# Transformer block: stick-breaking attention, gated convolution, product-key experts

A Trainium2 kernel in raw Bass, and a series of changes to it. Each change is traced through the code, then its result is given.

The kernel processes 1024 rows in eight blocks of 128: norm, projections, stick-breaking attention over eight heads, a gated short convolution, the output product, a second norm and the ranking that picks 128 experts per row. Block 0 runs its front steps alone; afterwards one loop of 32 steps interleaves the front of block b with the expert sums of block b - 1. Sync streams 48 weight pieces per block through the four slots of `w_ring`, GpSimd gathers expert rows into `u_ring` and `v_ring`, PE multiplies into `acc`, `pz`, `pt` and `pm`, and the scalar and vector engines share the scratch buffers `ra`, `rb`, `rc` and `rd`. Semaphores carry every order between engines, and the vector engine orders most of its own dependent instructions through `own_v` with `step` and `settle`.

## The inputs

The reference program's inputs, by name, type and shape:

~~~text
x: float32 [1, 1024, 1024]
norm1_g: float32 [1, 1024]
w_in: float32 [1, 1024, 3072]
q_norm_g: float32 [1, 64]
k_norm_g: float32 [1, 64]
conv_w: float32 [1, 3, 512]
sb_out_g: float32 [1, 512]
conv_out_g: float32 [1, 512]
w_out: float32 [1, 1024, 1024]
norm2_g: float32 [1, 1024]
peer_w_q: float32 [1, 1024, 2048]
peer_sub_keys: float32 [1, 2, 128, 128]
peer_u: float32 [1, 16384, 1024]
peer_v: float32 [1, 16384, 1024]
~~~

## The kernel

This version passes the check below.

~~~python
from contextlib import ExitStack
import concourse.bass as bass
from concourse import mybir
F32 = mybir.dt.float32
BF16 = mybir.dt.bfloat16
U32 = mybir.dt.uint32
I32 = mybir.dt.int32
ALU = mybir.AluOpType
ACT = mybir.ActivationFunctionType
AX_X = mybir.AxisListType.X
P = 128
D = 1024
S = 1024
BLOCKS = S // P
KD = D // P
HEADS = 8
DH = 64
DSB = HEADS * DH
CH = DSB // P
SCALE = DH ** -0.5
PH = 8
TOPK = 16
NKEYS = 128
PICKS = PH * TOPK
GROUP = 4
GROUPS = PICKS // GROUP
U_SLOTS = 8
V_SLOTS = 16
W_SLOTS = 4
PIECES = 48
PIECE_Q, PIECE_K, PIECE_V, PIECE_XC, PIECE_C, PIECE_B, PIECE_OUT, PIECE_PEER = 0, 4, 8, 12, 16, 20, 24, 32
EPS = 1e-6
MASKED = -1e30
TAKEN = -3e38
MAGIC = float(0x5F3759DF)
S_NORM1 = 0
S_PROJ = 2
S_QK = 4
S_CONV = 5
S_HEAD = 6
S_SB = 15
S_OUT = 16
S_NORM2 = 18
S_PEER = 19
S_RANK = 21
S_JOIN = 25
S_LOOK = 27
S_LAST = 28
PIECES_AT = {**{S_PROJ + i: (4 * i, 4 * i + 4) for i in range(3)},
             **{S_CONV + i: (12 + 2 * i, 14 + 2 * i) for i in range(6)},
             **{S_OUT + i: (24 + 4 * i, 28 + 4 * i) for i in range(2)},
             **{S_PEER + i: (32 + 4 * i, 36 + 4 * i) for i in range(4)}}
C_G1, C_CONV, C_GCV, C_GSB, C_GQ, C_GK, C_END = 0, 8, 20, 24, 28, 29, 30
def build(nc, x, wstream, chan, keys, norm2_g, peer_u, peer_v, out):
    with ExitStack() as ctx:
        def sb(name, shape, dt=F32):
            return ctx.enter_context(nc.sbuf_tensor(name, shape, dt))
        def ps(name, shape):
            return ctx.enter_context(nc.psum_tensor(name, shape, F32))
        def sem(name):
            return ctx.enter_context(nc.semaphore(name))
        u_ring = sb("u_ring", [P, U_SLOTS, D])
        v_ring = sb("v_ring", [P, V_SLOTS, D])
        w_ring = sb("w_ring", [P, W_SLOTS, 1024])
        kT = sb("kT", [P, CH, S])
        vals_sb = sb("vals_sb", [P, BLOCKS, DSB])
        x_next = sb("x_next", [P, D])
        x_mix = sb("x_mix", [P, D])
        h_next = sb("h_next", [P, D])
        h_mix = sb("h_mix", [P, D])
        hT = sb("hT", [P, KD, P])
        g2_all = sb("g2_all", [P, D])
        ra = sb("ra", [P, S])
        rb = sb("rb", [P, S])
        rc = sb("rc", [P, S])
        rd = sb("rd", [P, S])
        band = sb("band", [P, S + 7 * P], BF16)
        qT = sb("qT", [P, CH, P])
        uT = sb("uT", [P, CH, P + 2])
        cvT = sb("cvT", [P, CH, P])
        sbT = sb("sbT", [P, CH, P])
        diag = sb("diag", [P, 2, GROUP, P])
        keysT = sb("keysT", [P, 2 * NKEYS])
        ident = sb("ident", [P, P])
        ones = sb("ones", [P, 1])
        chan_sb = sb("chan_sb", [P, C_END])
        iota_i = sb("iota_i", [P, TOPK], I32)
        iota_f = sb("iota_f", [P, TOPK])
        top_v = sb("top_v", [P, 2 * PH, TOPK])
        top_i = sb("top_i", [P, 2 * PH, TOPK], U32)
        sum_v = sb("sum_v", [P, PH, TOPK])
        sum_p = sb("sum_p", [P, PH, TOPK], U32)
        top_f = rd[:, 0:256].rearrange("p (c k) -> p c k", c=2 * PH)
        pos = rd[:, 256:512].bitcast(U32).rearrange("p (i k) -> p i k", i=2)
        pos_f = rd[:, 512:768].rearrange("p (i k) -> p i k", i=2)
        sel = rd[:, 768:1024].rearrange("p (i k) -> p i k", i=2)
        gate_e = sb("gate_e", [P, PH, TOPK])
        gate_next = sb("gate_next", [P, PH, TOPK])
        gate_mix = sb("gate_mix", [P, PICKS])
        den = sb("den", [P, PH])
        rden = sb("rden", [P, PH])
        idx_next = sb("idx_next", [P, PICKS], U32)
        idx_mix = sb("idx_mix", [P, PICKS], U32)
        idx_now = sb("idx_now", [P, 2, V_SLOTS], U32)
        ss = sb("ss", [P, 2 * HEADS])
        rs_a = sb("rs_a", [P, 2 * HEADS])
        rs_t = sb("rs_t", [P, 2 * HEADS])
        inv1 = sb("inv1", [P, 1])
        invqk = sb("invqk", [P, 2 * HEADS])
        ss2 = sb("ss2", [P, 2])
        inv2 = sb("inv2", [P, 2])
        invh = sb("invh", [P, 1])
        dots = sb("dots", [P, 2, GROUP])
        acts = sb("acts", [P, 2, GROUP])
        wgt = sb("wgt", [P, 2, GROUP])
        acc = ps("acc", [P, D])
        pz = ps("pz", [P, S])
        pt = ps("pt", [P, 1024])
        pm = ps("pm", [P, 1024])
        po = pm[:, 512:1024]
        consts_in = sem("consts_in")
        consts_set = sem("consts_set")
        iota_set = sem("iota_set")
        x_in = sem("x_in")
        residual_in = sem("residual_in")
        w_in = [sem(f"w_in{i}") for i in range(W_SLOTS)]
        piece_done = sem("piece_done")
        norm1 = sem("norm1")
        h_ready = sem("h_ready")
        h_turned = sem("h_turned")
        hT_ready = sem("hT_ready")
        qk_sq = sem("qk_sq")
        qk_norm = sem("qk_norm")
        v_kept = sem("v_kept")
        qk_turned = sem("qk_turned")
        qkT_ready = sem("qkT_ready")
        xc_kept = sem("xc_kept")
        u_ready = sem("u_ready")
        cv_raw = sem("cv_raw")
        cv_sq = sem("cv_sq")
        cvT_ready = sem("cvT_ready")
        cv_ss = sem("cv_ss")
        cv_ss_kept = sem("cv_ss_kept")
        z_psum = sem("z_psum")
        z_masked = sem("z_masked")
        beta_ready = sem("beta_ready")
        a_ready = sem("a_ready")
        a_turned = sem("a_turned")
        aT_ready = sem("aT_ready")
        av_done = sem("av_done")
        sb_kept = sem("sb_kept")
        sb_turned = sem("sb_turned")
        sbT_ready = sem("sbT_ready")
        h2_ready = sem("h2_ready")
        h2_turned = sem("h2_turned")
        h2T_ready = sem("h2T_ready")
        pq_ready = sem("pq_ready")
        s_psum = sem("s_psum")
        s_ready = sem("s_ready")
        s_ranked = sem("s_ranked")
        gate_arg = sem("gate_arg")
        gate_exp = sem("gate_exp")
        picks_ready = sem("picks_ready")
        idx_taken = sem("idx_taken")
        idx_slice = sem("idx_slice")
        h_mix_set = sem("h_mix_set")
        x_mix_set = sem("x_mix_set")
        u_in = [sem(f"u_in{i}") for i in range(U_SLOTS)]
        v_in = [sem(f"v_in{i}") for i in range(V_SLOTS)]
        dots_done = sem("dots_done")
        gelu_done = sem("gelu_done")
        wgt_ready = sem("wgt_ready")
        diag_ready = sem("diag_ready")
        group_done = sem("group_done")
        acc_free = sem("acc_free")
        x_mix_free = sem("x_mix_free")
        y_out = sem("y_out")
        passed = sem("passed")
        own_v = sem("own_v")
        def wait(eng, s, value):
            if not (isinstance(value, int) and value <= 0):
                eng.wait_ge(s, value)
        def apart(eng):
            eng.sem_inc(passed, 1)
        def keys_of(b):
            return P if isinstance(b, int) else S
        def grid(ap, n):
            return ap.rearrange("p (a b) -> p a b", a=n)
        def spread(ap, n):
            return ap.unsqueeze(2).to_broadcast([ap.shape[0], ap.shape[1], n])
        block = ctx.enter_context(nc.Block())
        @block.sync
        def _(sp):
            sp.dma_start(chan_sb[:], chan).then_inc(consts_in, 16)
            sp.dma_start(keysT[:], keys).then_inc(consts_in, 16)
            sp.dma_start(g2_all[:], norm2_g.to_broadcast([P, D])).then_inc(consts_in, 16)
            def loads(b):
                wait(sp, s_ranked, 4 * b)
                sp.dma_start(rb[:], x[bass.ds(b * P, P), :]).then_inc(x_in, 16)
                for j in range(PIECES):
                    if j == PIECE_OUT - W_SLOTS:
                        wait(sp, x_mix_set, b)
                        sp.dma_start(x_next[:], x[bass.ds(b * P, P), :]).then_inc(residual_in, 16)
                    wait(sp, piece_done, b * PIECES + j - W_SLOTS + 1)
                    sp.dma_start(w_ring[:, j % W_SLOTS, :], wstream[j]).then_inc(w_in[j % W_SLOTS], 16)
            def store(b):
                sp.wait_ge(acc_free, b + 2)
                sp.dma_start(out[bass.ds(b * P, P), :], x_mix[:]).then_inc(y_out, 16)
                sp.wait_ge(y_out, 16 * (b + 1))
                sp.sem_inc(x_mix_free, 1)
            sp.sem_inc(x_mix_free, 1)
            loads(0)
            with sp.Fori(1, BLOCKS) as b:
                loads(b)
                store(b - 1)
            store(BLOCKS - 1)
            sp.wait_ge(y_out, 16 * BLOCKS)
        @block.gpsimd
        def _(pool):
            nc.gpsimd.memset(ident[:], 0.0).then_inc(consts_set, 1)
            nc.gpsimd.memset(band[:], 0.0).then_inc(consts_set, 1)
            nc.gpsimd.iota(iota_i[:], [[1, TOPK]], base=0, channel_multiplier=0).then_inc(iota_set, 1)
            nc.gpsimd.memset(ones[:], 1.0).then_inc(consts_set, 1)
            pool.wait_ge(consts_set, 3)
            nc.gpsimd.affine_select(out=ident[:], in_=ident[:], compare_op=ALU.not_equal, fill=1.0, base=0,
                                    pattern=[[-1, P]], channel_multiplier=1).then_inc(consts_set, 1)
            nc.gpsimd.affine_select(out=band[:], in_=band[:], compare_op=ALU.is_gt, fill=MASKED,
                                    base=(BLOCKS - 1) * P, pattern=[[-1, S + 7 * P]],
                                    channel_multiplier=1).then_inc(consts_set, 1)
            def take(b):
                pool.wait_ge(picks_ready, b + 1)
                apart(pool)
                nc.gpsimd.tensor_copy(idx_mix[:], idx_next[:]).then_inc(idx_taken, 1)
                pool.wait_ge(idx_taken, b + 1)
                apart(pool)
            def two_rounds(b, m):
                for r in range(2):
                    first = m * 2 * V_SLOTS + r * V_SLOTS
                    nc.gpsimd.tensor_copy(idx_now[:, r, :], idx_mix[:, bass.ds(first, V_SLOTS)]).then_inc(idx_slice, 1)
                    pool.wait_ge(idx_slice, (b * (PICKS // V_SLOTS)) + 2 * m + r + 1)
                    apart(pool)
                    for g in range(V_SLOTS // GROUP):
                        n = b * GROUPS + (2 * m + r) * (V_SLOTS // GROUP) + g
                        wait(pool, dots_done, n + 1 - U_SLOTS // GROUP)
                        apart(pool)
                        for j in range(g * GROUP, (g + 1) * GROUP):
                            nc.gpsimd.indirect_dma_start(
                                out=u_ring[:, j % U_SLOTS, :], out_offset=None, in_=peer_u,
                                in_offset=bass.IndirectOffsetOnAxis(ap=idx_now[:, r, j:j + 1], axis=0),
                            ).then_inc(u_in[j % U_SLOTS], 16)
                        wait(pool, group_done, n + 1 - V_SLOTS // GROUP)
                        apart(pool)
                        for j in range(g * GROUP, (g + 1) * GROUP):
                            nc.gpsimd.indirect_dma_start(
                                out=v_ring[:, j, :], out_offset=None, in_=peer_v,
                                in_offset=bass.IndirectOffsetOnAxis(ap=idx_now[:, r, j:j + 1], axis=0),
                            ).then_inc(v_in[j], 16)
            rounds = PICKS // (2 * V_SLOTS)
            take(0)
            two_rounds(0, 0)
            with pool.Fori(1, rounds) as m:
                two_rounds(0, m)
            with pool.Fori(1, BLOCKS) as b:
                take(b)
                with pool.Fori(0, rounds) as m:
                    two_rounds(b, m)
        @block.tensor
        def _(pe):
            def piece(b, j):
                pe.wait_ge(w_in[j % W_SLOTS], 16 * (b * (PIECES // W_SLOTS) + j // W_SLOTS + 1))
                return w_ring[:, j % W_SLOTS, :]
            def product(b, j):
                w = piece(b, j)
                if j < PIECE_XC:
                    o = (pm[:, 0:512], pm[:, 512:1024], pz[:, 0:512])[j // 4]
                    terms = [(o, hT[:, k, :], w[:, (k % 2) * 512:(k % 2 + 1) * 512], k == 0, k == KD - 1)
                             for k in (2 * (j % 4), 2 * (j % 4) + 1)]
                elif PIECE_OUT <= j < PIECE_PEER:
                    o, half = (pm, pz)[(j - PIECE_OUT) // 4], (j % 4) // 2
                    src = (sbT, cvT)[half]
                    terms = [(o[:, half * 512:(half + 1) * 512], src[:, c, :],
                              w[:, (c % 2) * 512:(c % 2 + 1) * 512], c == 0, c == CH - 1)
                             for c in (2 * (j % 2), 2 * (j % 2) + 1)]
                else:
                    q = (j - PIECE_PEER) // 4
                    bank = 0 if j < PIECE_OUT else (q % 2) * 512
                    o = pm[:, bank + (j % 4) * P:bank + (j % 4 + 1) * P]
                    terms = [(o, w[:, k * P:(k + 1) * P], hT[:, k, :], k == 0, k == KD - 1) for k in range(KD)]
                for o, left, right, start, stop in terms:
                    mm = nc.tensor.matmul(o, left, right, start=start, stop=stop)
                mm.then_inc(piece_done, 1)
            def turn(dst, src, tiles):
                for t in range(tiles):
                    mm = nc.tensor.transpose(dst[:, t * P:(t + 1) * P], src[:, t * P:(t + 1) * P], ident[:])
                return mm
            def scores(b, i):
                if i == 0:
                    pe.wait_ge(v_kept, b + 1)
                    pe.wait_ge(qkT_ready, 2 * b + 2)
                wait(pe, z_masked, b * HEADS + i)
                r = DH * (i % 2)
                for o in range(0, keys_of(b), 512):
                    mm = nc.tensor.matmul(pz[:, o:min(o + 512, keys_of(b))], qT[r:r + DH, i // 2, :],
                                          kT[r:r + DH, i // 2, o:min(o + 512, keys_of(b))],
                                          start=True, stop=True)
                mm.then_inc(z_psum, 1)
            def values(b, h):
                pe.wait_ge(aT_ready, b * HEADS + h + 1)
                tiles = keys_of(b) // P
                for t in range(tiles):
                    mm = nc.tensor.matmul(po[:, h * DH:(h + 1) * DH], rd[:, t * P:(t + 1) * P],
                                          vals_sb[:, t, h * DH:(h + 1) * DH],
                                          start=(t == 0), stop=(t == tiles - 1))
                mm.then_inc(av_done, 1)
            def peer_scores(b, q):
                pe.wait_ge(pq_ready, 4 * b + q + 1)
                if q >= 2:
                    pe.wait_ge(s_ready, 4 * b + q - 1)
                o = (q % 2) * 512
                for c in range(4):
                    mm = nc.tensor.matmul(pz[:, o + c * P:o + (c + 1) * P], rd[:, o + c * P:o + (c + 1) * P],
                                          keysT[:, (c % 2) * NKEYS:(c % 2 + 1) * NKEYS],
                                          start=True, stop=True)
                mm.then_inc(s_psum, 1)
            def early(b, t):
                if t == S_QK + 1:
                    pe.wait_ge(qk_norm, 2 * b + 2)
                    turn(pt, rb, 8).then_inc(qk_turned, 1)
                if S_HEAD < t <= S_HEAD + HEADS:
                    h = t - S_HEAD - 1
                    pe.wait_ge(a_ready, b * HEADS + h + 1)
                    if h >= 1:
                        pe.wait_ge(aT_ready, b * HEADS + h)
                    turn(pt, rb, keys_of(b) // P).then_inc(a_turned, 1)
            def late(b, t):
                if t == S_NORM1 + 1:
                    pe.wait_ge(h_ready, b + 1)
                    wait(pe, h2T_ready, b)
                    turn(pt, ra, KD).then_inc(h_turned, 1)
                if S_HEAD < t <= S_HEAD + HEADS:
                    values(b, t - S_HEAD - 1)
                if S_HEAD - 1 <= t < S_HEAD - 1 + HEADS:
                    scores(b, t - S_HEAD + 1)
                if t == S_CONV + 6:
                    pe.wait_ge(cv_sq, b + 1)
                    for c in range(CH):
                        mm = nc.tensor.matmul(pm[:, 0:1], h_next[:, 512 + c * P:512 + (c + 1) * P], ones[:],
                                              start=(c == 0), stop=(c == CH - 1))
                    mm.then_inc(cv_ss, 1)
                if t == S_SB:
                    pe.wait_ge(sb_kept, b + 1)
                    turn(pt, rd, CH).then_inc(sb_turned, 1)
                if t == S_NORM2:
                    pe.wait_ge(h2_ready, b + 1)
                    turn(pt, h_next, KD).then_inc(h2_turned, 1)
                if t == S_PROJ:
                    pe.wait_ge(hT_ready, b + 1)
                    wait(pe, s_ready, b * 4)
                if t == S_CONV + 2:
                    pe.wait_ge(xc_kept, b + 1)
                if t == S_CONV + 4:
                    pe.wait_ge(u_ready, b + 1)
                if t == S_OUT:
                    pe.wait_ge(sbT_ready, b + 1)
                    pe.wait_ge(cvT_ready, b + 1)
                    pe.wait_ge(cv_ss_kept, b + 1)
                if t == S_PEER:
                    pe.wait_ge(h2T_ready, b + 1)
                for j in range(*PIECES_AT.get(t, (0, 0))):
                    if j in (PIECE_PEER + 8, PIECE_PEER + 12):
                        pe.wait_ge(pq_ready, 4 * b + (j - PIECE_PEER) // 4 - 1)
                    product(b, j)
                if S_PEER + 1 <= t < S_PEER + 5:
                    peer_scores(b, t - S_PEER - 1)
            def mix(b, n):
                pe.wait_ge(diag_ready, b * GROUPS + n + 1)
                if n == 0:
                    pe.wait_ge(acc_free, b + 1)
                for j in range(GROUP):
                    k = n * GROUP + j
                    pe.wait_ge(v_in[k % V_SLOTS], 16 * (b * (PICKS // V_SLOTS) + k // V_SLOTS + 1))
                    for half in range(2):
                        mm = nc.tensor.matmul(acc[:, half * 512:(half + 1) * 512], diag[:, n % 2, j, :],
                                              v_ring[:, k % V_SLOTS, half * 512:(half + 1) * 512],
                                              start=(k == 0), stop=(k == PICKS - 1))
                mm.then_inc(group_done, 1)
            pe.wait_ge(consts_in, 48)
            pe.wait_ge(consts_set, 5)
            for t in range(S_LAST + 1):
                early(0, t)
                late(0, t)
            with pe.Fori(1, BLOCKS) as b:
                for t in range(GROUPS):
                    early(b, t)
                    if t >= 1:
                        mix(b - 1, t - 1)
                    late(b, t)
                mix(b - 1, GROUPS - 1)
            for n in range(GROUPS):
                mix(BLOCKS - 1, n)
        @block.scalar
        def _(act):
            copy = ACT.Copy
            def front(b, t):
                if t == S_NORM1 + 1:
                    act.wait_ge(norm1, b + 1)
                    nc.scalar.activation(ra[:, 0:D], rb[:], copy, scale=inv1[:]).then_inc(h_ready, 1)
                if t == S_QK:
                    act.wait_ge(piece_done, b * PIECES + PIECE_K + 4)
                    for i in range(2):
                        nc.scalar.activation(rc[:, i * 512:(i + 1) * 512], pm[:, i * 512:(i + 1) * 512],
                                             ACT.Square).then_inc(qk_sq, 1)
                if t == S_QK + 1:
                    act.wait_ge(qk_turned, b + 1)
                    nc.scalar.activation(qT[:], grid(pt[:, 0:512], CH), copy,
                                         scale=chan_sb[:, C_GQ:C_GQ + 1]).then_inc(qkT_ready, 1)
                    nc.scalar.activation(kT[:, :, bass.ds(b * P, P)], grid(pt[:, 512:1024], CH), copy,
                                         scale=chan_sb[:, C_GK:C_GK + 1]).then_inc(qkT_ready, 1)
                    act.wait_ge(piece_done, b * PIECES + PIECE_V + 4)
                    nc.scalar.activation(vals_sb[:, bass.ds(b, 1), :], pz[:, 0:512].unsqueeze(1),
                                         copy).then_inc(v_kept, 1)
                if t == S_CONV + 2:
                    act.wait_ge(piece_done, b * PIECES + PIECE_XC + 4)
                    nc.scalar.activation(h_next[:, 0:512], pm[:, 0:512], copy).then_inc(xc_kept, 1)
                if t == S_CONV + 6:
                    act.wait_ge(cv_raw, b + 1)
                    nc.scalar.activation(h_next[:, 512:1024], h_next[:, 0:512], ACT.Square).then_inc(cv_sq, 1)
                if S_HEAD < t <= S_HEAD + HEADS:
                    h = t - S_HEAD - 1
                    act.wait_ge(a_turned, b * HEADS + h + 1)
                    wait(act, av_done, b * HEADS + h)
                    if h == 0:
                        wait(act, s_psum, 4 * b)
                    n = keys_of(b)
                    nc.scalar.activation(rd[:, 0:n], pt[:, 0:n], copy).then_inc(aT_ready, 1)
                if S_HEAD <= t < S_HEAD + HEADS:
                    i = t - S_HEAD
                    act.wait_ge(z_masked, b * HEADS + i + 1)
                    n = keys_of(b)
                    nc.scalar.activation(rb[:, 0:n], ra[:, 0:n], ACT.Sigmoid, scale=SCALE)
                    nc.scalar.activation(rc[:, 0:n], ra[:, 0:n], ACT.Sigmoid, scale=-SCALE).then_inc(beta_ready, 1)
                if t == S_SB:
                    act.wait_ge(av_done, (b + 1) * HEADS)
                    nc.scalar.activation(rd[:, 0:512], po, copy).then_inc(sb_kept, 1)
                if t == S_NORM2 + 1:
                    act.wait_ge(h2_turned, b + 1)
                    nc.scalar.activation(hT[:], grid(pt[:], KD), copy).then_inc(h2T_ready, 1)
                if S_RANK <= t < S_RANK + 4:
                    q, o = t - S_RANK, ((t - S_RANK) % 2) * 512
                    act.wait_ge(s_psum, 4 * b + q + 1)
                    if q >= 2:
                        act.wait_ge(s_ranked, 4 * b + q - 1)
                    nc.scalar.activation(rb[:, o:o + 512], pz[:, o:o + 512], copy).then_inc(s_ready, 1)
                if S_PEER + 1 <= t < S_PEER + 5:
                    q, o = t - S_PEER - 1, ((t - S_PEER - 1) % 2) * 512
                    act.wait_ge(piece_done, b * PIECES + PIECE_PEER + 4 * (q + 1))
                    if q == 0:
                        act.wait_ge(sb_turned, b + 1)
                    nc.scalar.activation(rd[:, o:o + 512], pm[:, o:o + 512], copy).then_inc(pq_ready, 1)
                if t == S_LOOK:
                    act.wait_ge(gate_arg, b + 1)
                    nc.scalar.activation(gate_e[:], gate_e[:], ACT.Exp).then_inc(gate_exp, 1)
            def diagonals(b, n):
                act.wait_ge(wgt_ready, b * GROUPS + n + 1)
                if n == 0:
                    act.wait_ge(acc_free, b + 1)
                else:
                    wait(act, group_done, b * GROUPS + n - 1)
                for j in range(GROUP):
                    a = nc.scalar.activation(diag[:, n % 2, j, :], ident[:], copy, scale=wgt[:, n % 2, j:j + 1])
                a.then_inc(diag_ready, 1)
            def gelu(b, n):
                act.wait_ge(dots_done, b * GROUPS + n + 1)
                nc.scalar.activation(acts[:, n % 2, :], dots[:, n % 2, :], ACT.Gelu).then_inc(gelu_done, 1)
            def take_h(b):
                act.wait_ge(picks_ready, b + 1)
                nc.scalar.activation(h_mix[:], h_next[:], copy).then_inc(h_mix_set, 1)
            def take_gates(b):
                nc.scalar.activation(gate_mix[:], gate_next[:].rearrange("p h k -> p (h k)"),
                                     copy).then_inc(h_mix_set, 1)
            def take_residual(b):
                act.wait_ge(x_mix_free, b + 1)
                nc.scalar.activation(x_mix[:], x_next[:], copy).then_inc(x_mix_set, 1)
            act.wait_ge(consts_in, 48)
            act.wait_ge(consts_set, 5)
            for t in range(S_LAST + 1):
                front(0, t)
            take_h(0)
            take_gates(0)
            with act.Fori(1, BLOCKS) as b:
                for t in range(GROUPS):
                    if t >= 1:
                        diagonals(b - 1, t - 1)
                    front(b, t)
                    gelu(b - 1, t)
                    if t == 1:
                        take_residual(b - 1)
                take_h(b)
                diagonals(b - 1, GROUPS - 1)
                take_gates(b)
            for n in range(GROUPS):
                if n >= 1:
                    diagonals(BLOCKS - 1, n - 1)
                gelu(BLOCKS - 1, n)
                if n == 1:
                    take_residual(BLOCKS - 1)
            diagonals(BLOCKS - 1, GROUPS - 1)
        @block.vector
        def _(dve):
            V = nc.vector
            count = {"here": 0, "front": 0}
            def step(ins):
                ins.then_inc(own_v, 1)
                count["here"] += 1
            def settle(b):
                dve.wait_ge(own_v, b * count["front"] + count["here"])
            def inverse_root(b, o, sums, n, scale, done=None):
                a, t = rs_a[:, 0:n], rs_t[:, 0:n]
                step(V.tensor_scalar(a, sums, scale, EPS, ALU.mult, ALU.add))
                settle(b)
                step(V.tensor_scalar(o.bitcast(I32), a.bitcast(I32), 1, None, ALU.logical_shift_right))
                settle(b)
                step(V.tensor_scalar(o.bitcast(I32), o.bitcast(I32), -1.0, MAGIC, ALU.mult, ALU.add))
                settle(b)
                for i in range(4):
                    step(V.tensor_tensor(t, o, o, ALU.mult))
                    settle(b)
                    step(V.scalar_tensor_tensor(t, t, -0.5, a, ALU.mult, ALU.mult))
                    settle(b)
                    last = V.scalar_tensor_tensor(o, t, 1.5, o, ALU.add, ALU.mult)
                    if i == 3 and done is not None:
                        last.then_inc(done, 1)
                    else:
                        step(last)
                        settle(b)
            def square_sum(b, src, junk, o):
                step(V.tensor_tensor_reduce(junk, src, src, 1.0, 0.0, ALU.mult, ALU.add, o))
            def mask(b, i):
                dve.wait_ge(z_psum, b * HEADS + i + 1)
                if i >= 1:
                    dve.wait_ge(a_ready, b * HEADS + i)
                apart(dve)
                n = keys_of(b)
                V.tensor_tensor(ra[:, 0:n], pz[:, 0:n], band[:, bass.ds((BLOCKS - 1 - b) * P, n)],
                                ALU.add).then_inc(z_masked, 1)
            def stick(b, i):
                n = keys_of(b)
                dve.wait_ge(beta_ready, b * HEADS + i + 1)
                step(V.tensor_tensor_scan(ra[:, 0:n][:, ::-1], rc[:, 0:n][:, ::-1], rc[:, 0:n][:, ::-1], 1.0,
                                          ALU.mult, ALU.bypass))
                settle(b)
                V.tensor_tensor(rb[:, 0:n - 1], rb[:, 0:n - 1], ra[:, 1:n], ALU.mult).then_inc(a_ready, 1)
            def rank(b, q):
                dve.wait_ge(s_ready, 4 * b + q + 1)
                o = (q % 2) * 512
                apart(dve)
                row = lambda r, c: r[:, o + c * NKEYS:o + (c + 1) * NKEYS]
                for c in range(4):
                    step(V.max(top_v[:, 4 * q + c, 0:8], row(rb, c)))
                settle(b)
                apart(dve)
                for c in range(4):
                    step(V.max_index(top_i[:, 4 * q + c, 0:8], top_v[:, 4 * q + c, 0:8], row(rb, c)))
                for c in range(4):
                    step(V.match_replace(row(rc, c), top_v[:, 4 * q + c, 0:8], row(rb, c), TAKEN))
                settle(b)
                apart(dve)
                for c in range(4):
                    step(V.max(top_v[:, 4 * q + c, 8:16], row(rc, c)))
                settle(b)
                apart(dve)
                for c in range(4):
                    i = V.max_index(top_i[:, 4 * q + c, 8:16], top_v[:, 4 * q + c, 8:16], row(rc, c))
                i.then_inc(s_ranked, 1)
            def combine(b, q):
                dve.wait_ge(s_ranked, 4 * b + 4)
                h0 = 4 * q
                first = top_v[:, 2 * h0:2 * h0 + 8:2, :].unsqueeze(3).to_broadcast([P, 4, TOPK, TOPK])
                second = top_v[:, 2 * h0 + 1:2 * h0 + 8:2, :].unsqueeze(2).to_broadcast([P, 4, TOPK, TOPK])
                step(V.tensor_tensor(rc[:].rearrange("p (h i j) -> p h i j", h=4, i=TOPK), first, second, ALU.add))
                settle(b)
                apart(dve)
                row = lambda r, c: r[:, c * 256:(c + 1) * 256]
                for c in range(4):
                    step(V.max(sum_v[:, h0 + c, 0:8], row(rc, c)))
                settle(b)
                apart(dve)
                for c in range(4):
                    step(V.max_index(sum_p[:, h0 + c, 0:8], sum_v[:, h0 + c, 0:8], row(rc, c)))
                for c in range(4):
                    step(V.match_replace(row(ra, c), sum_v[:, h0 + c, 0:8], row(rc, c), TAKEN))
                settle(b)
                apart(dve)
                for c in range(4):
                    step(V.max(sum_v[:, h0 + c, 8:16], row(ra, c)))
                settle(b)
                apart(dve)
                for c in range(4):
                    step(V.max_index(sum_p[:, h0 + c, 8:16], sum_v[:, h0 + c, 8:16], row(ra, c)))
                settle(b)
            def look_up(b, q):
                if q == 0:
                    flat = sum_p[:].rearrange("p h k -> p (h k)")
                    step(V.tensor_scalar(pos[:, 0, :], flat, 4, None, ALU.logical_shift_right))
                    step(V.tensor_scalar(pos[:, 1, :], flat, 15, None, ALU.bitwise_and))
                    step(V.tensor_copy(top_f[:], top_i[:]))
                    settle(b)
                    step(V.tensor_copy(pos_f[:], pos[:]))
                    settle(b)
                k0 = q * 64
                for half, r in ((0, ra), (1, rc)):
                    hot = r[:, 0:1024].rearrange("p (k a) -> p k a", a=TOPK)
                    step(V.tensor_tensor(hot, iota_f[:].unsqueeze(1).to_broadcast([P, 64, TOPK]),
                                         spread(pos_f[:, half, k0:k0 + 64], TOPK), ALU.is_equal))
                settle(b)
                for half, r in ((0, ra), (1, rc)):
                    hot = r[:, 0:1024].rearrange("p (h k a) -> p h k a", h=4, a=TOPK)
                    step(V.tensor_tensor(hot, hot, top_f[:, 8 * q + half:8 * q + 8:2, :].unsqueeze(2)
                                         .to_broadcast([P, 4, TOPK, TOPK]), ALU.mult))
                settle(b)
                for half, r in ((0, ra), (1, rc)):
                    hot = r[:, 0:1024].rearrange("p (k a) -> p k a", a=TOPK)
                    step(V.tensor_reduce(sel[:, half, k0:k0 + 64], hot, AX_X, ALU.add))
                settle(b)
            def early(b, t):
                if t == S_NORM1:
                    dve.wait_ge(x_in, 16 * (b + 1))
                    square_sum(b, rb[:], ra[:, 0:D], ss[:, 0:1])
                    settle(b)
                    inverse_root(b, inv1[:], ss[:, 0:1], 1, 1.0 / D, done=norm1)
                if t == S_PROJ:
                    dve.wait_ge(h_turned, b + 1)
                    V.tensor_tensor(hT[:], grid(pt[:], KD), spread(chan_sb[:, C_G1:C_G1 + KD], P),
                                    ALU.mult).then_inc(hT_ready, 1)
                if S_HEAD <= t < S_HEAD + HEADS:
                    mask(b, t - S_HEAD)
                if t == S_CONV + 4:
                    step(V.tensor_copy(uT[:, :, 0:2], uT[:, :, P:P + 2]))
                    settle(b)
                    dve.wait_ge(xc_kept, b + 1)
                    dve.wait_ge(piece_done, b * PIECES + PIECE_C + 4)
                    V.tensor_tensor(uT[:, :, 2:P + 2], grid(pm[:, 0:512], CH), grid(h_next[:, 0:512], CH),
                                    ALU.mult).then_inc(u_ready, 1)
                if t == S_CONV + 6:
                    dve.wait_ge(piece_done, b * PIECES + PIECE_B + 4)
                    V.tensor_tensor(grid(h_next[:, 0:512], CH), grid(pm[:, 0:512], CH),
                                    grid(h_next[:, 512:1024], CH), ALU.mult).then_inc(cv_raw, 1)
                    dve.wait_ge(cv_raw, b + 1)
                    V.tensor_tensor(cvT[:], grid(h_next[:, 0:512], CH), spread(chan_sb[:, C_GCV:C_GCV + CH], P),
                                    ALU.mult).then_inc(cvT_ready, 1)
                if t == S_CONV + 7:
                    dve.wait_ge(cv_ss, b + 1)
                    V.tensor_copy(ss2[:, 1:2], pm[:, 0:1]).then_inc(cv_ss_kept, 1)
                if t == S_OUT:
                    dve.wait_ge(sb_turned, b + 1)
                    V.tensor_tensor(sbT[:], grid(pt[:, 0:512], CH), spread(chan_sb[:, C_GSB:C_GSB + CH], P),
                                    ALU.mult).then_inc(sbT_ready, 1)
                if t == S_NORM2:
                    dve.wait_ge(residual_in, 16 * (b + 1))
                    for i in range(2):
                        for n, o in enumerate((pm, pz)):
                            if i == 0:
                                dve.wait_ge(piece_done, b * PIECES + PIECE_OUT + 4 * (n + 1))
                            xs = x_next[:, n * 512:(n + 1) * 512]
                            step(V.scalar_tensor_tensor(xs, o[:, i * 512:(i + 1) * 512], inv2[:, i:i + 1], xs,
                                                        ALU.mult, ALU.add))
                        settle(b)
                    square_sum(b, x_next[:], ra[:, 0:D], ss[:, 0:1])
                    settle(b)
                    inverse_root(b, invh[:], ss[:, 0:1], 1, 1.0 / D)
                    V.scalar_tensor_tensor(h_next[:], x_next[:], invh[:], g2_all[:], ALU.mult,
                                           ALU.mult).then_inc(h2_ready, 1)
                if t in (S_JOIN, S_JOIN + 1):
                    combine(b, t - S_JOIN)
                if t == S_JOIN + 1:
                    V.tensor_tensor(gate_e[:], sum_v[:], sum_v[:, :, 0:1].to_broadcast([P, PH, TOPK]),
                                    ALU.subtract).then_inc(gate_arg, 1)
                if t in (S_LOOK, S_LOOK + 1):
                    look_up(b, t - S_LOOK)
            def late(b, t):
                if t == S_QK:
                    dve.wait_ge(qk_sq, 2 * (b + 1))
                    step(V.tensor_reduce(ss[:], grid(rc[:], 2 * HEADS), AX_X, ALU.add))
                    settle(b)
                    inverse_root(b, invqk[:], ss[:], 2 * HEADS, 1.0 / DH)
                    for i in range(2):
                        V.tensor_tensor(grid(rb[:, i * 512:(i + 1) * 512], HEADS),
                                        grid(pm[:, i * 512:(i + 1) * 512], HEADS),
                                        spread(invqk[:, i * HEADS:(i + 1) * HEADS], DH),
                                        ALU.mult).then_inc(qk_norm, 1)
                if S_HEAD <= t < S_HEAD + HEADS:
                    stick(b, t - S_HEAD)
                if t == S_CONV + 4:
                    y = grid(h_next[:, 512:1024], CH)
                    tap = lambda w, c: chan_sb[:, C_CONV + w * CH + c:C_CONV + w * CH + c + 1]
                    dve.wait_ge(u_ready, b + 1)
                    for c in range(CH):
                        step(V.tensor_scalar(y[:, c, :], uT[:, c, 0:P], tap(0, c), None, ALU.mult))
                    for w in (1, 2):
                        settle(b)
                        for c in range(CH):
                            step(V.scalar_tensor_tensor(y[:, c, :], uT[:, c, w:w + P], tap(w, c), y[:, c, :],
                                                        ALU.mult, ALU.add))
                    settle(b)
                if t == S_SB:
                    dve.wait_ge(sb_kept, b + 1)
                    square_sum(b, rd[:, 0:512], rb[:, 0:512], ss2[:, 0:1])
                    settle(b)
                    inverse_root(b, inv2[:], ss2[:], 2, 1.0 / DSB)
                if S_RANK <= t < S_RANK + 4:
                    rank(b, t - S_RANK)
                if t == S_LAST:
                    dve.wait_ge(gate_exp, b + 1)
                    step(V.tensor_reduce(den[:], gate_e[:], AX_X, ALU.add))
                    settle(b)
                    step(V.reciprocal(rden[:], den[:]))
                    settle(b)
                    wait(dve, h_mix_set, 2 * b)
                    step(V.tensor_tensor(gate_next[:], gate_e[:], spread(rden[:], TOPK), ALU.mult))
                    wait(dve, idx_taken, b)
                    V.scalar_tensor_tensor(idx_next[:], sel[:, 0, :], float(NKEYS), sel[:, 1, :], ALU.mult,
                                           ALU.add).then_inc(picks_ready, 1)
            def weights(b, n):
                dve.wait_ge(gelu_done, b * GROUPS + n + 1)
                if n == 0:
                    dve.wait_ge(h_mix_set, 2 * b + 2)
                V.tensor_tensor(wgt[:, n % 2, :], acts[:, n % 2, :], gate_mix[:, n * GROUP:(n + 1) * GROUP],
                                ALU.mult).then_inc(wgt_ready, 1)
            def dot(b, n):
                for j in range(GROUP):
                    k = n * GROUP + j
                    dve.wait_ge(u_in[k % U_SLOTS], 16 * (b * (PICKS // U_SLOTS) + k // U_SLOTS + 1))
                    u = u_ring[:, k % U_SLOTS, :]
                    d = V.tensor_tensor_reduce(u, u, h_mix[:], 1.0, 0.0, ALU.mult, ALU.add,
                                               dots[:, n % 2, j:j + 1])
                d.then_inc(dots_done, 1)
            def finish(b):
                dve.wait_ge(group_done, (b + 1) * GROUPS)
                dve.wait_ge(x_mix_set, b + 1)
                V.tensor_tensor(x_mix[:], acc[:], x_mix[:], ALU.add).then_inc(acc_free, 1)
            dve.sem_inc(acc_free, 1)
            step(V.memset(uT[:], 0.0))
            step(V.memset(kT[:], 0.0))
            step(V.memset(vals_sb[:], 0.0))
            dve.wait_ge(iota_set, 1)
            step(V.tensor_copy(iota_f[:], iota_i[:]))
            settle(0)
            set_up = count["here"]
            dve.wait_ge(consts_in, 48)
            dve.wait_ge(consts_set, 5)
            for t in range(S_LAST + 1):
                early(0, t)
                late(0, t)
            count["front"] = count["here"] - set_up
            dve.wait_ge(h_mix_set, 1)
            dot(0, 0)
            with dve.Fori(1, BLOCKS) as b:
                count["here"] = set_up
                for t in range(GROUPS):
                    if t >= 1:
                        weights(b - 1, t - 1)
                    early(b, t)
                    if t >= 1:
                        dot(b - 1, t)
                    late(b, t)
                weights(b - 1, GROUPS - 1)
                dve.wait_ge(h_mix_set, 2 * b + 1)
                dot(b, 0)
                finish(b - 1)
            for n in range(1, GROUPS):
                weights(BLOCKS - 1, n - 1)
                dot(BLOCKS - 1, n)
            weights(BLOCKS - 1, GROUPS - 1)
            finish(BLOCKS - 1)
def kernel(x, norm1_g, w_in, q_norm_g, k_norm_g, conv_w, sb_out_g, conv_out_g, w_out, norm2_g, peer_w_q,
           peer_sub_keys, peer_u, peer_v):
    import numpy as np
    import concourse.bacc as bacc
    from concourse.bass_utils import run_bass_kernel_spmd
    def by_rows(w):
        n = w.shape[1] // 512
        w = w.reshape(4, 2, P, n, 512).transpose(3, 0, 2, 1, 4)
        return w.reshape(4 * n, P, 1024)
    def by_columns(w):
        n = w.shape[1] // P
        return w.reshape(KD, P, n, P).transpose(2, 1, 0, 3).reshape(n, P, 1024)
    a = {k: np.asarray(v)[0] for k, v in dict(
        x=x, norm1_g=norm1_g, w_in=w_in, q_norm_g=q_norm_g, k_norm_g=k_norm_g, conv_w=conv_w, sb_out_g=sb_out_g,
        conv_out_g=conv_out_g, w_out=w_out, peer_w_q=peer_w_q, peer_sub_keys=peer_sub_keys, peer_u=peer_u,
        peer_v=peer_v).items()}
    part = [a["w_in"][:, i * DSB:(i + 1) * DSB] for i in range(6)]
    wstream = np.concatenate([by_rows(part[0]), by_rows(part[1]), by_rows(part[2]), by_columns(part[3]),
                              by_columns(part[5]), by_columns(part[4]), by_rows(a["w_out"]),
                              by_columns(a["peer_w_q"])])
    chan = np.concatenate([
        a["norm1_g"].reshape(KD, P).T, a["conv_w"].reshape(3, CH, P).transpose(2, 0, 1).reshape(P, 3 * CH),
        a["conv_out_g"].reshape(CH, P).T, a["sb_out_g"].reshape(CH, P).T,
        np.concatenate([a["q_norm_g"]] * 2)[:, None], np.concatenate([a["k_norm_g"]] * 2)[:, None]], axis=1)
    arrays = {
        "x_in_dram": a["x"], "wstream": wstream, "chan": chan,
        "keys": a["peer_sub_keys"].transpose(2, 0, 1).reshape(P, 2 * NKEYS), "norm2": np.asarray(norm2_g),
        "table_u": a["peer_u"], "table_v": a["peer_v"],
    }
    arrays = {k: np.ascontiguousarray(v) for k, v in arrays.items()}
    nc = bacc.Bacc("TRN2", target_bir_lowering=False, num_devices=1)
    ins = [nc.dram_tensor(k, v.shape, F32, kind="ExternalInput").ap() for k, v in arrays.items()]
    out = nc.dram_tensor("y_out_dram", (S, D), F32, kind="ExternalOutput").ap()
    build(nc, *ins, out)
    r = run_bass_kernel_spmd(nc, [arrays], core_ids=[0])
    return r.results[0]["y_out_dram"].reshape(1, S, D)
~~~

## The check

Each version is built for the chip and then run in the instruction-level simulator with its race detector on. The run must end, and the outputs must be finite and agree with the reference within bounds. A version can fail by a data race (a PSUM bank conflict among them), a semaphore race, a deadlock, NaN or inf, wrong values, a read of memory that it has not written, or a refusal by the build. The simulator fills memory that was never written with NaN and refuses most reads of bytes that still belong to an earlier tile.

## Change 1, to the kernel above

~~~diff
--- before.py
+++ after.py
@@ -573,7 +573,7 @@
                     i = V.max_index(top_i[:, 4 * q + c, 8:16], top_v[:, 4 * q + c, 8:16], row(rc, c))
                 i.then_inc(s_ranked, 1)
             def combine(b, q):
-                dve.wait_ge(s_ranked, 4 * b + 4)
+                dve.wait_ge(s_ranked, 4 * b + 3 + q)
                 h0 = 4 * q
                 first = top_v[:, 2 * h0:2 * h0 + 8:2, :].unsqueeze(3).to_broadcast([P, 4, TOPK, TOPK])
                 second = top_v[:, 2 * h0 + 1:2 * h0 + 8:2, :].unsqueeze(2).to_broadcast([P, 4, TOPK, TOPK])
~~~

The change makes `combine` wait for `s_ranked` at `4 * b + 3 + q`, so its first call waits for one count fewer and its second call is unaltered. Two things are to be checked: whether every `top_v` row read by `combine(b, 0)` is complete at that count, and whether its write of `rc` comes after the last `max_index` reads of `rc` in `rank(b, 3)`.

In `combine(b, 0)` the value of `h0` is 0, so `first` and `second` take rows 0 to 7 of `top_v`. `rank(b, q)` fills rows `4 * q + c`, so these rows come from the calls with q = 0 and q = 1. Each call of `rank` increments `s_ranked` once, on its last `max_index`. A count of 4b + 3 therefore means that the calls for q = 0, 1 and 2 have ended, and every `top_v` row that is read is complete.

In `rank(b, 3)` the offset `o` is 512, and its closing four `max_index` instructions read `rc` columns 512 to 1023. The `settle(b)` before them covers the instructions up to the second set of `max`, not these four. Their sole increment is the one that brings `s_ranked` to 4b + 4.

`combine(b, 0)` opens with a `tensor_tensor` that writes all 1024 columns of `rc`, and its wait is met by `rank(b, 2)`. Program order does not fill the gap: the Trainium skill's VectorE page calls the drain between instructions a gap between starts, not a fence. The write of `rc` races with those reads.

Verdict: it fails with a data race.

Result: the version failed with a data race.

~~~text
RaceCondition: Single-core race (core 0)
WRITE(rc) without proper synchronization with prior op READ(rc) which is DVE instruction #198, but this WRITE is only synchronized with DVE instructions through #197.
Prior Instruction I-4424 : DVE MaxIndex out=[dt.uint32@top_i_set+200:[[256, 128], [1, 8]]] in=[dt.float32@top_v_set+200:[[256, 128], [1, 8]], dt.float32@rc_set+512:[[1024, 128], [1, 128]]] 
Current Instruction I-4429 : DVE TensorTensor wait:S[s_ranked]>=3 out=[dt.float32@rc_set:[[1024, 128], [1, 1024]]] in=[dt.float32@top_v_set:[[256, 128], [32, 4], [1, 16], [0, 16]], dt.float32@top_v_set+16:[[256, 128], [32, 4], [0, 16], [1, 16]]] op=AluOpType.add  update:S[own_v]++1
~~~

## Change 2, to the kernel above

~~~diff
--- before.py
+++ after.py
@@ -657,13 +657,9 @@
                                     ALU.mult).then_inc(sbT_ready, 1)
                 if t == S_NORM2:
                     dve.wait_ge(residual_in, 16 * (b + 1))
-                    for i in range(2):
-                        for n, o in enumerate((pm, pz)):
-                            if i == 0:
-                                dve.wait_ge(piece_done, b * PIECES + PIECE_OUT + 4 * (n + 1))
-                            xs = x_next[:, n * 512:(n + 1) * 512]
-                            step(V.scalar_tensor_tensor(xs, o[:, i * 512:(i + 1) * 512], inv2[:, i:i + 1], xs,
-                                                        ALU.mult, ALU.add))
+                    for i, o in ((1, pz), (0, pm)):
+                        dve.wait_ge(piece_done, b * PIECES + PIECE_OUT + 8 - 4 * i)
+                        step(V.scalar_tensor_tensor(x_next[:], o[:], inv2[:, i:i + 1], x_next[:], ALU.mult, ALU.add))
                         settle(b)
                     square_sum(b, x_next[:], ra[:, 0:D], ss[:, 0:1])
                     settle(b)
~~~

The change replaces four half-width residual updates of `x_next` with two full-width ones, first from `pz` with `inv2[:, 1:2]`, then from `pm` with `inv2[:, 0:1]`. Two things are to be checked: whether `product` leaves in `pz` and `pm` the output columns and source halves that these updates assume, and whether each `piece_done` wait covers every piece written to the buffer read after it.

`product` sends pieces 24 to 27 to `pm` and 28 to 31 to `pz`, by `(j - PIECE_OUT) // 4`. Within each buffer `half` puts the `sbT` product in columns 0 to 511 and the `cvT` product in columns 512 to 1023. So `pm` holds both sources for output columns 0 to 511, and `pz` both for the rest. The new updates take `pz` as the convolution source and `pm` as the attention source over all 1024 columns, so the sums are wrong. That fault shows only when outputs are compared.

The wait fails earlier, in block 0. For `i` = 1 the count is 24 + 8 - 4 = 28. Each piece adds one to `piece_done`, so 28 covers pieces 0 to 27, and none of the four output pieces, 28 to 31, that write `pz`. The `scalar_tensor_tensor` then reads both banks of `pz` while PE may be writing piece 28 into the first.

No other wait places this read after those matmuls. The Trainium skill's PSUM page says that two engines on one bank and quadrant collide without arbitration, so the read of `pz` is a real bank conflict.

Verdict: it fails with a data race.

Result: the version failed with a data race.

~~~text
PsumBankConflict: PSUM bank conflict (core 0): DVE READ(pz) and the earlier PE WRITE(pz) both use PSUM bank 2, partitions 0-31, and nothing orders them: the earlier instruction is PE instruction #177 and engine DVE is only synchronized with PE instructions through #176. Two engines may not access one 2048-byte PSUM bank within the same 32-partition quadrant at the same time, reads included and whether or not their bytes overlap (here partitions 0-127 on PE and 0-127 on DVE): the bank is one single-ported RAM per partition and the hardware does not arbitrate. On trn2 the NEFF runs to completion and NRT reports TRAINIUM_NC_ERROR_TYPE_PSUM_COLLISION (NRT_EXEC_COMPLETED_WITH_ERR, code 1004), a colliding read can return corrupted data and a colliding Activation or DVE write is mostly dropped; measured for every pairing of a PE write, an Activation read or write and a DVE read or write in one block, clean across quadrants and across banks. Order the two with a semaphore wait, or put them on different banks. (neuron-cc's scheduler fences such pairs, in a pass concourse does not run; Tile serializes the accesses to each PSUM bank.)
[cut]
~~~

## Change 3, to the kernel above

~~~diff
--- before.py
+++ after.py
@@ -709,6 +709,8 @@
                     inverse_root(b, inv2[:], ss2[:], 2, 1.0 / DSB)
                 if S_RANK <= t < S_RANK + 4:
                     rank(b, t - S_RANK)
+                if t == S_JOIN + 1:
+                    look_up(b, 0)
                 if t == S_LAST:
                     dve.wait_ge(gate_exp, b + 1)
                     step(V.tensor_reduce(den[:], gate_e[:], AX_X, ALU.add))
@@ -722,8 +724,6 @@
                                            ALU.add).then_inc(picks_ready, 1)
             def weights(b, n):
                 dve.wait_ge(gelu_done, b * GROUPS + n + 1)
-                if n == 0:
-                    dve.wait_ge(h_mix_set, 2 * b + 2)
                 V.tensor_tensor(wgt[:, n % 2, :], acts[:, n % 2, :], gate_mix[:, n * GROUP:(n + 1) * GROUP],
                                 ALU.mult).then_inc(wgt_ready, 1)
             def dot(b, n):
~~~

The change adds a call of `look_up(b, 0)` at step `S_JOIN + 1`, keeping the later one, and removes the `h_mix_set` wait from `weights`. Two things are to be checked: whether the `gelu_done` wait alone orders the `gate_mix` read in `weights(b, 0)` after `take_gates(b)`, and whether the added call finds `sum_p` and `top_i` complete and `ra`, `rc` and `rd` free to overwrite.

`take_gates(0)` stands before the scalar engine's loop, and `gelu(0, 0)` is in the first trip. For later blocks `take_gates(b)` closes trip b, and `gelu(b, 0)` follows in the next trip or in the closing loop. Each block issues 32 gelus, so `gelu_done` reaches 32b + 1 only through `gelu(b, 0)`. The Trainium skill's PSUM page states that the scalar queue is strict FIFO and that an increment attached to an engine instruction fires on its completion. The remaining wait therefore places the `gate_mix` read after `take_gates(b)`.

The added call runs in `late` after `combine(b, 1)`, which ends with `settle(b)`; `sum_p` is complete, and so are all accesses to `ra` and `rc`. `combine` waited for 4b + 4 on `s_ranked`, so `top_i` is complete. That count also lies behind the fourth `s_ready`, whose copy waited for the fourth `s_psum`, so PE has finished reading `rd`.

Both calls end with `settle(b)`, and the later one recomputes the same values from unchanged inputs. The added call's ten steps enter `count["front"]` and every later block alike, so the `own_v` targets agree.

Verdict: it passes the check.

Result: the version passed the check.

## Change 4, to the kernel above

~~~diff
--- before.py
+++ after.py
@@ -740,8 +740,6 @@
                 V.tensor_tensor(x_mix[:], acc[:], x_mix[:], ALU.add).then_inc(acc_free, 1)
             dve.sem_inc(acc_free, 1)
             step(V.memset(uT[:], 0.0))
-            step(V.memset(kT[:], 0.0))
-            step(V.memset(vals_sb[:], 0.0))
             dve.wait_ge(iota_set, 1)
             step(V.tensor_copy(iota_f[:], iota_i[:]))
             settle(0)
@@ -784,13 +782,15 @@
     def by_columns(w):
         n = w.shape[1] // P
         return w.reshape(KD, P, n, P).transpose(2, 1, 0, 3).reshape(n, P, 1024)
+    def conv_first(pieces):
+        return pieces.reshape(2, 2, 2, P, 1024)[:, ::-1].transpose(1, 0, 2, 3, 4).reshape(8, P, 1024)
     a = {k: np.asarray(v)[0] for k, v in dict(
         x=x, norm1_g=norm1_g, w_in=w_in, q_norm_g=q_norm_g, k_norm_g=k_norm_g, conv_w=conv_w, sb_out_g=sb_out_g,
         conv_out_g=conv_out_g, w_out=w_out, peer_w_q=peer_w_q, peer_sub_keys=peer_sub_keys, peer_u=peer_u,
         peer_v=peer_v).items()}
     part = [a["w_in"][:, i * DSB:(i + 1) * DSB] for i in range(6)]
     wstream = np.concatenate([by_rows(part[0]), by_rows(part[1]), by_rows(part[2]), by_columns(part[3]),
-                              by_columns(part[5]), by_columns(part[4]), by_rows(a["w_out"]),
+                              by_columns(part[5]), by_columns(part[4]), conv_first(by_rows(a["w_out"])),
                               by_columns(a["peer_w_q"])])
     chan = np.concatenate([
         a["norm1_g"].reshape(KD, P).T, a["conv_w"].reshape(3, CH, P).transpose(2, 0, 1).reshape(P, 3 * CH),
~~~

The change removes the initial memsets of `kT` and `vals_sb` and reorders the `w_out` pieces in `wstream` through `conv_first`. Two things are to be checked: whether every part of `kT` and `vals_sb` that `scores` and `values` read has been written by then, and whether each reordered piece meets the source, `sbT` or `cvT`, and the destination that `product` gives its index.

Each block writes 128 columns of `kT` through `kT[:, :, bass.ds(b * P, P)]` and one tile of `vals_sb`. In block 0 `keys_of` gives 128, so `scores` reads exactly the columns just written. In the loop `keys_of` gives 1024 from the first trip on. At b = 1 only columns 0 to 255 of `kT` have been written, while the first matmul of `scores(1, 0)` reads columns 0 to 511. With the memset gone, columns 256 to 511 have not been written by then. The mask cannot help, since NaN plus -1e30 stays NaN. `values` would meet tiles 2 to 7 of `vals_sb` in the same state, but it runs after `scores`.

`conv_first` is a second fault. It orders the pieces as convolution rows for both column halves, then attention rows for both. `product` still pairs pieces 24 and 25 with `sbT`, and sends pieces 26 and 27, now for output columns 512 to 1023, into `pm`.

Those products are wrong from block 0, yet wrong numbers are found only by comparing outputs. The read of unwritten `kT` columns stops the run first.

Verdict: it reads memory that it has not written, or goes out of bounds.

Result: the version read memory that it had not written, or went out of bounds.

~~~text
RuntimeError: Attempt to read data for sbuf tensor kT (id: 9) accessed memory that's partially uninitialized
~~~

## Change 5, to the kernel above

~~~diff
--- before.py
+++ after.py
@@ -306,11 +306,10 @@
                 mm.then_inc(z_psum, 1)
             def values(b, h):
                 pe.wait_ge(aT_ready, b * HEADS + h + 1)
-                tiles = keys_of(b) // P
-                for t in range(tiles):
+                for t in range(BLOCKS):
                     mm = nc.tensor.matmul(po[:, h * DH:(h + 1) * DH], rd[:, t * P:(t + 1) * P],
                                           vals_sb[:, t, h * DH:(h + 1) * DH],
-                                          start=(t == 0), stop=(t == tiles - 1))
+                                          start=(t == 0), stop=(t == BLOCKS - 1))
                 mm.then_inc(av_done, 1)
             def peer_scores(b, q):
                 pe.wait_ge(pq_ready, 4 * b + q + 1)
@@ -331,7 +330,7 @@
                     pe.wait_ge(a_ready, b * HEADS + h + 1)
                     if h >= 1:
                         pe.wait_ge(aT_ready, b * HEADS + h)
-                    turn(pt, rb, keys_of(b) // P).then_inc(a_turned, 1)
+                    turn(pt, rb, BLOCKS).then_inc(a_turned, 1)
             def late(b, t):
                 if t == S_NORM1 + 1:
                     pe.wait_ge(h_ready, b + 1)
@@ -370,8 +369,8 @@
                     if j in (PIECE_PEER + 8, PIECE_PEER + 12):
                         pe.wait_ge(pq_ready, 4 * b + (j - PIECE_PEER) // 4 - 1)
                     product(b, j)
-                if S_PEER + 1 <= t < S_PEER + 5:
-                    peer_scores(b, t - S_PEER - 1)
+                if S_PEER + 2 <= t < S_PEER + 6:
+                    peer_scores(b, t - S_PEER - 2)
             def mix(b, n):
                 pe.wait_ge(diag_ready, b * GROUPS + n + 1)
                 if n == 0:
~~~

The change makes `values` and the attention-weight `turn` process all `BLOCKS` tiles in every block, and moves each `peer_scores` call one step later. Two things are to be checked: whether every `rd` column that `values` reads in block 0 has been written with suitable data, and whether the later `peer_scores` calls still satisfy the `s_psum`, `s_ready` and `pq_ready` waits without a cycle or early overwrite.

In block 0 the scalar engine's head copy is `nc.scalar.activation(rd[:, 0:n], pt[:, 0:n], copy)`, with `n` = 128. The wider `turn` does find data: `rb` columns 128 to 1023 hold the normalised queries and keys, and all eight tiles of `pt` are written. Only the first tile passes on into `rd`. The other writers of `rd`, at `S_SB`, at the `pq_ready` copies and in `look_up`, all come after the eight heads.

`values(0, 0)` waits for `aT_ready` at 1, which covers that one tile, then loops over eight. Its second matmul takes `rd` columns 128 to 255, which nothing has written. The matching `vals_sb` tiles are zero, but NaN times zero is NaN, so the zeros do not excuse the read.

The moved `peer_scores` calls keep their order. At step 21 PE needs `pq_ready` at 4b + 1, given at step 20, and then raises `s_psum`. The scalar engine takes that count and only then refills `rd` for later calls. No circle forms there, so the unwritten `rd` columns in block 0 decide.

Verdict: it reads memory that it has not written, or goes out of bounds.

Result: the version read memory that it had not written, or went out of bounds.

~~~text
RuntimeError: Attempt to read data for sbuf tensor rd (id: 20) accessed memory that's uninitialized
~~~
